# A change to a kernel

A Trainium2 kernel in Tile. Each change is traced through the code before it is run; then its result is given, and at the end why.

## The inputs

From the reference program:

~~~python
D_MODEL = 1024
BATCH = 1
SEQ = 512
DEPTH = 2
HEAD_DIM = 64
ROPE_THETA = 10000.0
NORM_EPS = 1e-6
PLE_DIM = 256
BLOCK = 128
A_HEADS = 8
IDX_HEADS = 8
IDX_DIM = 64
TOPK_MAX = 256
B_HEADS = 8
B_KV_HEADS = 2
B_WINDOW = 128
C_HEADS = 8
C_PATTERNS = ((128, 1), (512, 4), (2048, 16))
D_HEADS = 4
D_QK_DIM = 64
D_V_DIM = 128
A_WIDTH = A_HEADS * HEAD_DIM
B_WIDTH = B_HEADS * HEAD_DIM
C_WIDTH = C_HEADS * HEAD_DIM
D_WIDTH = D_HEADS * D_V_DIM
EVEN_SPLITS = (A_WIDTH, HEAD_DIM, HEAD_DIM, IDX_HEADS * IDX_DIM, IDX_DIM, IDX_HEADS, A_WIDTH,
               B_WIDTH, B_KV_HEADS * HEAD_DIM, B_KV_HEADS * HEAD_DIM, B_WIDTH)
ODD_SPLITS = (C_WIDTH, C_WIDTH, C_WIDTH, C_WIDTH,
              D_HEADS * 2 * D_QK_DIM, D_HEADS * 2 * D_QK_DIM, D_WIDTH, D_WIDTH)
kernel_name = 'hybrid_dsa_swa_dilated_diff_trunk'
~~~

The reference program's inputs, by name, type and shape:

~~~text
x: float32 [1, 512, 1024]
p: float32 [2, 1, 512, 256]
norm_gain: float32 [2, 1024]
w_in_even: float32 [1, 1024, 3016]
w_out_even: float32 [1, 1024, 1024]
a_q_gain: float32 [1, 64]
a_k_gain: float32 [1, 64]
idx_k_gain: float32 [1, 64]
b_q_gain: float32 [1, 64]
b_k_gain: float32 [1, 64]
b_sinks: float32 [1, 8]
w_in_odd: float32 [1, 1024, 4096]
w_out_odd: float32 [1, 1024, 1024]
c_q_gain: float32 [1, 64]
c_k_gain: float32 [1, 64]
d_q_gain: float32 [1, 64]
d_k_gain: float32 [1, 64]
d_lambda_q1: float32 [1, 64]
d_lambda_k1: float32 [1, 64]
d_lambda_q2: float32 [1, 64]
d_lambda_k2: float32 [1, 64]
d_subln_gain: float32 [1, 128]
ple_norm_gain: float32 [2, 1024]
w_ple_gate: float32 [2, 1024, 1024]
w_ple_proj: float32 [2, 256, 1024]
~~~

## The kernel

This version passes the check below. Lines that stand in the diff are not repeated here, as marked.

~~~python
import math
from contextlib import ExitStack
import numpy as np
import concourse.bass as bass
import concourse.tile as tile
from concourse import mybir
from concourse._compat import with_exitstack
F32 = mybir.dt.float32
F32R = mybir.dt.float32r
AF = mybir.ActivationFunctionType
ALU = mybir.AluOpType
AX = mybir.AxisListType
P = 128
T = 512
NT = T // P
D = 1024
NK = D // P
HD = 64
# ... lines 19 to 24 stand in the diff
EVEN = dict(aq=0, ak=512, av=576, iq=640, ik=1152, iw=1216, ag=1224, bq=1736, bk=2248, bv=2376, bg=2504)
ODD = dict(cq=0, ck=512, cv=1024, cg=1536, dq=2048, dk=2560, dv=3072, dg=3584)
@with_exitstack
def tile_trunk(ctx: ExitStack, tc: tile.TileContext, a: dict, out: bass.AP):
    nc = tc.nc
    PSUM = bass.MemoryType.PSUM
    const = ctx.enter_context(tc.tile_pool(name="const", bufs=1))
    sb = ctx.enter_context(tc.tile_pool(name="sb", bufs=2))
    ps = ctx.enter_context(tc.tile_pool(name="ps", bufs=1, space=PSUM))
    cnt = [0]
# ... lines 35 to 42 stand in the diff
        return ps.tile([P, 512], F32, name=uid("ob"), tag="ob", bufs=1)
    def slot(shape, dt=F32):
        return sb.tile(shape, dt, name=uid("slot"), tag="slot", bufs=5)
    def tmp(shape=(P, 512), tag="t", bufs=4, dt=F32):
        return sb.tile(list(shape), dt, name=uid(tag), tag=tag, bufs=bufs)
    def tiny(n, tag="tiny", bufs=8):
        return sb.tile([P, n], F32, name=uid(tag), tag=f"{tag}{n}", bufs=bufs)
    X = const.tile([P, NT, D], F32, name="X")
    xsrc = a["x"][0].rearrange("(t p) d -> p t d", p=P)
# ... lines 52 to 58 stand in the diff
    ident = const.tile([P, P], F32, name="ident")
    nc.sync.dma_start(out=ident, in_=a["c_ident"])
    cs = const.tile([P, NT, HD], F32, name="cs")
    nc.sync.dma_start(out=cs, in_=a["c_cos"].rearrange("(t p) d -> p t d", p=P))
    sn = const.tile([P, NT, HD], F32, name="sn")
    nc.sync.dma_start(out=sn, in_=a["c_sin"].rearrange("(t p) d -> p t d", p=P))
    mcausal = const.tile([P, T], F32, name="mcausal")
    nc.sync.dma_start(out=mcausal, in_=a["c_causal"])
    mhalf = const.tile([P, 8], F32, name="mhalf")
    nc.vector.memset(mhalf, -0.5)
    AT = const.tile([P, 2, NK, T], F32R, name="AT")
    Y = const.tile([P, NK, T], F32, name="Y")
    def hilo(hi, lo, src):
# ... lines 72 to 77 stand in the diff
            raw = sb.tile([P, 512], F32, name=uid("raw"), tag="raw", bufs=4)
            o = 0
            for src, w in parts:
                nc.sync.dma_start(out=raw[:, o:o + w], in_=src[kt * P:(kt + 1) * P, :])
                o += w
            w2 = sb.tile([P, 2, 512], F32R, name=uid("w2"), tag="w2", bufs=8)
# ... lines 84 to 89 stand in the diff
        act = AT if act is None else act
        banks = {}
        last = len(pieces) - 1
        def mms(t, i):
            kt, w2 = pieces[i]
            for c, (xa, wa) in enumerate(PASSES):
                nc.tensor.matmul(banks[t][:, :n], act[:, xa, kt, t * P:(t + 1) * P], w2[:, wa, :n],
                                 start=(i == 0 and c == 0), stop=(i == last and c == 2))
        if order == "kt":
            for t in tiles:
                banks[t] = mm_bank()
            for i in range(last + 1):
                for t in tiles:
                    mms(t, i)
            for t in tiles:
                evac(t, banks[t])
        else:
            for t in tiles:
                banks[t] = mm_bank()
# ... lines 109 to 115 stand in the diff
        for i, (kt, w2) in enumerate(pieces):
            for m in range(4):
# ... lines 118 to 128 stand in the diff
        rs = tiny(n)
        nc.gpsimd.tensor_tensor(out=rs, in0=e, in1=mhalf[:, :n], op=ALU.pow)
        return rs
    def norm_tile(t, g):
        h = sb.tile([P, D], F32, name=uid("h"), tag="h", bufs=1)
        ss = tiny(1)
        nc.scalar.activation(out=h, in_=X[:, t, :], func=AF.Square, scale=1.0 / 32.0, accum_out=ss)
        rs = rs_pow(ss, 1, EPS)
# ... lines 137 to 143 stand in the diff
            hs = slice(half * 4, half * 4 + 4)
            bv = b.rearrange("p (k n) -> p k n", k=4)
            hilo(AT[:, 0, hs, t * P:(t + 1) * P], AT[:, 1, hs, t * P:(t + 1) * P], bv)
    def rope_gain(src, qscale, name_bufs="tab"):
        tab = sb.tile([P, 2, NT, HD], F32, name=uid("tab"), tag="tab", bufs=4)
        g = sb.tile([P, 2, HD], F32, name=uid("gq"), tag="gq", bufs=2)
        nc.sync.dma_start(out=g[:, 0, :], in_=src.partition_broadcast(P))
        nc.sync.dma_start(out=g[:, 1, 0:32], in_=src[32:64].partition_broadcast(P))
        nc.sync.dma_start(out=g[:, 1, 32:64], in_=src[0:32].partition_broadcast(P))
        rope_table(tab[:, 0], tab[:, 1], g, qscale)
        return tab
    def rope_table(tc_, ts_, g, qscale):
        for tab, base, i in ((tc_, cs, 0), (ts_, sn, 1)):
            nc.vector.scalar_tensor_tensor(
                out=tab, in0=base, scalar=qscale,
                in1=g[:, i, :].unsqueeze(1).to_broadcast([P, NT, HD]), op0=ALU.mult, op1=ALU.mult)
    def rope(raw, nh, tabc, tabs, normed):
        if normed:
            sq = tmp()
            nc.scalar.activation(out=sq[:, :nh * HD], in_=raw, func=AF.Square)
            ss = tiny(nh)
            nc.vector.tensor_reduce(out=ss, in_=sq[:, :nh * HD].rearrange("p (h d) -> p h d", h=nh),
                                    axis=AX.X, op=ALU.add)
            rs = rs_pow(ss, nh, HD * EPS)
        else:
            rs = None
        t1 = tmp()
        t2 = tmp()
        nc.vector.tensor_tensor(out=t1[:, :nh * HD].rearrange("p (h d) -> p h d", h=nh),
                                in0=raw.rearrange("p (h d) -> p h d", h=nh), in1=tabc, op=ALU.mult)
        nc.vector.tensor_tensor(out=t2[:, :nh * HD].rearrange("p (h s d) -> p h s d", h=nh, s=2),
                                in0=raw.rearrange("p (h s d) -> p h s d", h=nh, s=2)[:, :, ::-1, :],
                                in1=tabs.rearrange("p h (s d) -> p h s d", s=2), op=ALU.mult)
        nc.vector.tensor_tensor(out=t1[:, :nh * HD], in0=t1[:, :nh * HD], in1=t2[:, :nh * HD], op=ALU.add)
        return t1, rs
    def head_evac(dst, tab, normed=True):
        def evac(t, bank):
            raw = tmp(tag="raww", bufs=2)
            nc.scalar.copy(out=raw, in_=bank)
            bc = [P, 8, HD]
            y, rs = rope(raw, 8, tab[0][:, t, :].unsqueeze(1).to_broadcast(bc),
                         tab[1][:, t, :].unsqueeze(1).to_broadcast(bc), normed)
            if normed:
# ... lines 187 to 211 stand in the diff
                mine = []
                for kb in range(nkb):
                    nc.tensor.transpose(b[:, o:o + P], prs[j][:, kb * P:(kb + 1) * P], ident)
                    mine.append(pt[:, o:o + P])
                    o += P
# ... lines 217 to 296 stand in the diff
                th = tmp()
                nc.scalar.activation(out=th, in_=bank, func=AF.Tanh, scale=0.5)
                nc.vector.scalar_tensor_tensor(out=th, in0=th, scalar=1.0, in1=pws[c][:, t, :],
                                               op0=ALU.add, op1=ALU.mult)
                xs = X[:, t, c * 512:(c + 1) * 512]
                nc.vector.scalar_tensor_tensor(out=xs, in0=th, scalar=0.5, in1=xs, op0=ALU.mult, op1=ALU.add)
# ... lines 303 to 309 stand in the diff
        norm_tile(t, gain)
    we = a["w_in_even"][0]
    def ecols(k):
        return cols(we, EVEN[k])
    iqT = slot([P, 4, T])
# ... lines 315 to 321 stand in the diff
        src = a[gname][0]
        nc.sync.dma_start(out=g[:, 0, :], in_=src.partition_broadcast(P))
        nc.sync.dma_start(out=g[:, 1, 0:32], in_=src[32:64].partition_broadcast(P))
        nc.sync.dma_start(out=g[:, 1, 32:64], in_=src[0:32].partition_broadcast(P))
        rope_table(ktab[:, 0, :, i, :], ktab[:, 1, :, i, :], g, sc)
    kTe = slot([P, 4, T])
    Ve = const.tile([P, NT, 200], F32, name="Ve")
    def small_evac(t, bank):
        raw = tmp(tag="raww", bufs=2)
        nc.scalar.copy(out=raw[:, :256], in_=bank[:, :256])
        nc.scalar.copy(out=Ve[:, t, :], in_=bank[:, 256:456])
        y, rs = rope(raw[:, :256], 4, ktab[:, 0, t], ktab[:, 1, t], True)
        z = tmp()
# ... lines 335 to 351 stand in the diff
            rel = tmp()
            nc.scalar.activation(out=rel[:, :n], in_=b[:, :n], func=AF.Relu)
            w = Ve[:, qb, 192 + h:193 + h]
            if h == 0:
                nc.vector.scalar_tensor_tensor(out=acc[:, :n], in0=rel[:, :n], scalar=w, in1=causal(qb),
                                               op0=ALU.mult, op1=ALU.subtract)
            else:
                nc.vector.scalar_tensor_tensor(out=acc[:, :n], in0=rel[:, :n], scalar=w, in1=acc[:, :n],
                                               op0=ALU.mult, op1=ALU.add)
        return acc
    def select(qb, acc):
        n = (qb + 1) * P
        for _ in range(TOPK // 8):
            m8 = tiny(8, tag="m8", bufs=2)
            nc.vector.max(out=m8, in_=acc[:, :n])
            nc.vector.match_replace(out=acc[:, :n], in_to_replace=m8, in_values=acc[:, :n], imm_value=GONE)
        nc.vector.tensor_scalar(out=acc[:, :n], in0=acc[:, :n], scalar1=0.5 * GONE, scalar2=BIG,
                                op0=ALU.is_gt, op1=ALU.mult)
        return acc
    tab_bq = rope_gain(a["b_q_gain"][0], -1.0)
    tab_aq = rope_gain(a["a_q_gain"][0], -1.0)
    mwin = sb.tile([P, T], F32, name="mwin", tag="mk2", bufs=1)
    nc.sync.dma_start(out=mwin[:, :256], in_=a["c_window"])
# ... lines 375 to 421 stand in the diff
    def ocols(k):
        return cols(wd, ODD[k])
    tab_ck = rope_gain(a["c_k_gain"][0], 8.0)
    tab_cq = rope_gain(a["c_q_gain"][0], -1.0)
    tab_dk = rope_gain(a["d_k_gain"][0], 8.0)
    tab_dq = rope_gain(a["d_q_gain"][0], -1.0)
    mdil = sb.tile([P, T], F32, name="mdil", tag="mk2", bufs=1)
    nc.sync.dma_start(out=mdil, in_=a["c_dilated"])
    lq = tmp((P, 4, HD))
    for i, k in enumerate(("d_lambda_q1", "d_lambda_k1", "d_lambda_q2", "d_lambda_k2")):
        nc.sync.dma_start(out=lq[:, i, :], in_=a[k][0].partition_broadcast(P))
    lqv = lq.rearrange("p (u v) d -> p u v d", u=2)
    nc.vector.tensor_tensor(out=lqv[:, :, 0, :], in0=lqv[:, :, 0, :], in1=lqv[:, :, 1, :], op=ALU.mult)
    ld = const.tile([P, 2], F32, name="ld")
    nc.vector.tensor_reduce(out=ld, in_=lqv[:, :, 0, :], axis=AX.X, op=ALU.add)
    nc.scalar.activation(out=ld, in_=ld, func=AF.Exp)
    neglam = const.tile([P, 1], F32, name="neglam")
    nc.vector.tensor_tensor(out=neglam, in0=ld[:, 1:2], in1=ld[:, 0:1], op=ALU.subtract)
# ... lines 440 to 446 stand in the diff
        return evac
    ckT = slot([P, 4, T])
# ... lines 449 to 457 stand in the diff
    def attend_d(qb):
# ... lines 459 to 511 stand in the diff
    dkT = slot([P, 4, T])
    proj_tok(wdk, head_evac(dkT, (tab_dk[:, 0], tab_dk[:, 1])))
    wdv = weights(ocols("dv"), range(NK))
# ... lines 515 to 558 stand in the diff
    ang = np.arange(T, dtype=np.float32)[:, None] * inv[None, :].astype(np.float32)
    cos, sin = np.cos(ang).astype(np.float32), np.sin(ang).astype(np.float32)
    p = np.arange(P)[:, None]
    c = np.arange(T)[None, :]
    delta = 3 * P + p - c
    causal = np.where(delta >= 0, 0.0, BIG).astype(np.float32)
    mult = (delta <= 128).astype(np.int64) + (delta % 4 == 0) + (delta % 16 == 0)
    ok = (delta >= 0) & (mult > 0)
    dilated = np.where(ok, -np.log(np.maximum(mult, 1)), BIG).astype(np.float32)
    dist = p + P - np.arange(2 * P)[None, :]
    window = np.where((dist >= 0) & (dist < 128), 0.0, BIG).astype(np.float32)
    return {
        "c_ident": np.eye(P, dtype=np.float32),
        "c_cos": np.ascontiguousarray(np.concatenate([cos, cos], axis=1)),
        "c_sin": np.ascontiguousarray(np.concatenate([-sin, sin], axis=1)),
        "c_causal": causal,
        "c_dilated": dilated,
        "c_window": window,
    }
def kernel(**inputs):
    import concourse.bacc as bacc
    from concourse.bass_utils import run_bass_kernel_spmd
    nc = bacc.Bacc("TRN2", target_bir_lowering=False, num_devices=1)
    host = {k: np.ascontiguousarray(v) for k, v in inputs.items()}
    host.update(_constants())
    arrays, aps = {}, {}
    for name, arr in host.items():
        arrays[f"in_{name}_dram"] = arr
        aps[name] = nc.dram_tensor(f"in_{name}_dram", arr.shape, mybir.dt.from_np(arr.dtype), kind="ExternalInput").ap()
    out = nc.dram_tensor("out_0_dram", (1, T, D), F32, kind="ExternalOutput").ap()
    with tile.TileContext(nc) as tc:
        tile_trunk(tc, aps, out)
    r = run_bass_kernel_spmd(nc, [arrays], core_ids=[0])
    return r.results[0]["out_0_dram"]
~~~

## The check

Each version is built for the chip and then run in the instruction-level simulator with its race detector on. The run must end, and the outputs must be finite and agree with the reference within bounds. A version can fail by a data race, a semaphore race, a deadlock, NaN or inf, wrong values, a read of memory that it has not written, or a refusal by the build. The simulator fills memory that was never written with NaN and refuses most reads of bytes that still belong to an earlier tile. Tile gives a tile its slot at its first write; tiles of one tag take their slots in the order in which the code first writes them, while other ready work may be reordered; a deadlock over slots is found when the kernel is built.

## Change 1, to the kernel above

~~~diff
--- before.py
+++ after.py
@@ -19,6 +19,7 @@
 EPS = 1e-6
 BIG = 1.0e30
 GONE = -3.0e38
+BOOST = 300
 TOPK = 128
 IDX_SCALE = 512.0 ** -0.5
 LAMBDA_INIT = 0.8 - 0.6 * math.exp(-0.3)
@@ -35,8 +36,10 @@
     def uid(s):
         cnt[0] += 1
         return f"{s}{cnt[0]}"
-    def st_bank():
-        return ps.tile([P, 512], F32, name=uid("st"), tag="st", bufs=3)
+    def s_bank():
+        return ps.tile([P, 512], F32, name=uid("sk"), tag="sk", bufs=2)
+    def t_bank():
+        return ps.tile([P, 512], F32, name=uid("tk"), tag="tk", bufs=1)
     def mm_bank():
         return ps.tile([P, 512], F32, name=uid("mm"), tag="mm", bufs=4)
     def o_bank():
@@ -52,7 +55,7 @@
     for t in range(NT):
         nc.sync.dma_start(out=X[:, t, :], in_=xsrc[:, t, :])
     def gain_tile(src):
-        g = sb.tile([P, D], F32, name=uid("gain"), tag="gain", bufs=2)
+        g = sb.tile([P, D], F32, name=uid("gain"), tag="gain", bufs=1)
         nc.sync.dma_start(out=g, in_=src.partition_broadcast(P))
         return g
     gain = gain_tile(a["norm_gain"][0])
@@ -72,6 +75,9 @@
         nc.scalar.copy(out=hi, in_=src)
         nc.vector.tensor_tensor(out=lo, in0=src, in1=hi.bitcast(F32), op=ALU.subtract)
     def weights(parts, kts):
+        with tc.high_priority(offset=BOOST):
+            return weights_(parts, kts)
+    def weights_(parts, kts):
         pieces = []
         n = sum(w for _, w in parts)
         for kt in kts:
@@ -84,6 +90,7 @@
             hilo(w2[:, 0, :n], w2[:, 1, :n], raw[:, :n])
             pieces.append((kt, w2))
         return pieces, n
+    gated = {}
     PASSES = ((0, 0), (0, 1), (1, 0))
     def proj_tok(pieces_n, evac, tiles=range(NT), order="kt", act=None):
         pieces, n = pieces_n
@@ -109,7 +116,7 @@
                 for i in range(last + 1):
                     mms(t, i)
                 evac(t, banks[t])
-    def proj_gate(pieces_n, y0):
+    def proj_gate(pieces_n, y0, done):
         pieces, n = pieces_n
         banks = [mm_bank() for _ in range(4)]
         last = len(pieces) - 1
@@ -118,11 +125,20 @@
                 for c, (xa, wa) in enumerate(PASSES):
                     nc.tensor.matmul(banks[m], w2[:, wa, m * P:(m + 1) * P], AT[:, xa, kt, :],
                                      start=(i == 0 and c == 0), stop=(i == last and c == 2))
+        d = done * P
         for m in range(4):
+            y = Y[:, y0 + m, :]
             th = tmp()
             nc.scalar.activation(out=th, in_=banks[m], func=AF.Tanh, scale=0.5)
-            nc.vector.scalar_tensor_tensor(out=Y[:, y0 + m, :], in0=th, scalar=1.0, in1=banks[m],
-                                           op0=ALU.add, op1=ALU.mult)
+            if done:
+                nc.vector.scalar_tensor_tensor(out=th[:, :d], in0=th[:, :d], scalar=1.0, in1=banks[m][:, :d],
+                                               op0=ALU.add, op1=ALU.mult)
+            if done < NT:
+                nc.vector.scalar_tensor_tensor(out=y[:, d:], in0=th[:, d:], scalar=1.0, in1=banks[m][:, d:],
+                                               op0=ALU.add, op1=ALU.mult)
+            if done:
+                nc.vector.tensor_tensor(out=y[:, :d], in0=y[:, :d], in1=th[:, :d], op=ALU.mult)
+        gated[y0] = True
     def rs_pow(ss, n, eps):
         e = tiny(n)
         nc.gpsimd.tensor_scalar(out=e, in0=ss, scalar1=1.0, scalar2=eps, op0=ALU.mult, op1=ALU.add)
@@ -137,7 +153,7 @@
         nc.vector.scalar_tensor_tensor(out=h, in0=X[:, t, :], scalar=rs[:, 0:1], in1=g,
                                        op0=ALU.mult, op1=ALU.mult)
         for half in range(2):
-            b = st_bank()
+            b = t_bank()
             for i in range(4):
                 kt = half * 4 + i
                 nc.tensor.transpose(b[:, i * P:(i + 1) * P], h[:, kt * P:(kt + 1) * P], ident)
@@ -187,25 +203,23 @@
                 nc.vector.tensor_tensor(out=y.rearrange("p (h d) -> p h d", h=8),
                                         in0=y.rearrange("p (h d) -> p h d", h=8),
                                         in1=rs.unsqueeze(2).to_broadcast(bc), op=ALU.mult)
-            b = st_bank()
+            b = t_bank()
             for i in range(4):
                 nc.tensor.transpose(b[:, i * P:(i + 1) * P], y[:, i * P:(i + 1) * P], ident)
             nc.scalar.copy(out=dst[:, :, t * P:(t + 1) * P], in_=b.rearrange("p (k n) -> p k n", k=4))
         return evac
-    def exp_rows(bank, o, n, mask, init):
-        pr = sb.tile([P, 512], F32, name=uid("pr"), tag="pr", bufs=4)
-        nm = tiny(1, tag="nm")
+    def exp_rows(bank, o, n, mask, init, nm, den):
+        pr = sb.tile([P, 512], F32, name=uid("pr"), tag="pr", bufs=6)
         nc.vector.tensor_tensor_reduce(out=pr[:, :n], in0=bank[:, o:o + n], in1=mask, scale=1.0,
                                        scalar=init, op0=ALU.add, op1=ALU.min, accum_out=nm)
-        den = tiny(1, tag="den")
-        nc.scalar.activation(out=pr[:, :n], in_=pr[:, :n], func=AF.Exp, scale=-1.0, bias=nm[:, 0:1],
+        nc.scalar.activation(out=pr[:, :n], in_=pr[:, :n], func=AF.Exp, scale=-1.0, bias=nm,
                              accum_out=den)
-        return pr, nm, den
+        return pr
     def probs_t(prs, nkb):
         outs = []
         groups = [[0, 1]] if nkb * len(prs) <= 4 and len(prs) == 2 else [[j] for j in range(len(prs))]
         for grp in groups:
-            b = st_bank()
+            b = t_bank()
             o = 0
             pt = sb.tile([P, 512], F32, name=uid("pt"), tag="pt", bufs=2)
             for j in grp:
@@ -217,80 +231,88 @@
                 outs.append(mine)
             nc.scalar.copy(out=pt[:, :o], in_=b[:, :o])
         return outs
+    def scores(qT, kT, p, qb, key0, n, hk):
+        outs = []
+        for j in range(2):
+            if j == 0 or n > 256:
+                bank = s_bank()
+                off = 0
+            else:
+                off = n
+            rows = slice(64 * j, 64 * j + 64)
+            nc.tensor.matmul(bank[:, off:off + n], qT[rows, p, qb * P:(qb + 1) * P],
+                             kT(hk + j)[rows, key0 * P:key0 * P + n], start=True, stop=True)
+            outs.append((bank, off))
+        return outs
     def attend(qb, key0, qT, kT, V, mask, y0, sink=None):
         nkb = qb + 1 - key0
         n = nkb * P
         ob = o_bank()
         for p in range(4):
             prs = []
+            nm = tiny(2, tag="nm")
+            den = tiny(2, tag="den")
+            for j, (bank, off) in enumerate(scores(qT, kT, p, qb, key0, n, 2 * p)):
+                h = 2 * p + j
+                init = 3.0e38 if sink is None else sink[0][:, h:h + 1]
+                prs.append(exp_rows(bank, off, n, mask[:, :n], init, nm[:, j:j + 1], den[:, j:j + 1]))
+            if sink is not None:
+                es = tiny(2, tag="es")
+                nc.vector.tensor_tensor(out=es, in0=nm, in1=sink[1][:, 2 * p:2 * p + 2], op=ALU.add)
+                nc.scalar.activation(out=es, in_=es, func=AF.Exp)
+                nc.vector.tensor_tensor(out=den, in0=den, in1=es, op=ALU.add)
+            r = tiny(2, tag="r")
+            nc.vector.reciprocal(out=r, in_=den)
             for j in range(2):
-                h = 2 * p + j
-                if j == 0 or n > 256:
-                    sbk = st_bank()
-                    off = 0
-                else:
-                    off = n
-                rows = slice(64 * j, 64 * j + 64)
-                nc.tensor.matmul(sbk[:, off:off + n], qT[rows, p, qb * P:(qb + 1) * P],
-                                 kT(h)[rows, key0 * P:(qb + 1) * P], start=True, stop=True)
-                init = 3.0e38 if sink is None else sink[0][:, h:h + 1]
-                pr, nm, den = exp_rows(sbk, off, n, mask[:, :n], init)
-                if sink is not None:
-                    es = tiny(1, tag="es")
-                    nc.scalar.activation(out=es, in_=nm, func=AF.Exp, bias=sink[1][:, h:h + 1], scale=1.0)
-                    nc.vector.tensor_tensor(out=den, in0=den, in1=es, op=ALU.add)
-                r = tiny(1, tag="r")
-                nc.vector.reciprocal(out=r, in_=den)
-                nc.vector.tensor_scalar(out=pr[:, :n], in0=pr[:, :n], scalar1=r[:, 0:1], scalar2=None,
+                nc.vector.tensor_scalar(out=prs[j][:, :n], in0=prs[j][:, :n], scalar1=r[:, j:j + 1], scalar2=None,
                                         op0=ALU.mult)
-                prs.append(pr)
             pts = probs_t(prs, nkb)
             for kb in range(nkb):
                 for j in range(2):
                     nc.tensor.matmul(ob[64 * j:64 * j + 64, p * P:(p + 1) * P], V(2 * p + j, key0 + kb),
                                      pts[j][kb], start=(kb == 0), stop=(kb == nkb - 1))
+        put_y(y0, qb, ob, 0.5)
+    def put_y(y0, qb, bank, scale):
         ys = Y[:, y0:y0 + 4, qb * P:(qb + 1) * P]
-        nc.vector.scalar_tensor_tensor(out=ys, in0=ob.rearrange("p (k n) -> p k n", k=4), scalar=0.5, in1=ys,
-                                       op0=ALU.mult, op1=ALU.mult)
-    def split_y(y0, t):
-        ts_ = slice(t * P, (t + 1) * P)
-        hilo(AT[:, 0, y0:y0 + 4, ts_], AT[:, 1, y0:y0 + 4, ts_], Y[:, y0:y0 + 4, ts_])
+        bv = bank.rearrange("p (k n) -> p k n", k=4)
+        if gated.get(y0):
+            nc.vector.scalar_tensor_tensor(out=ys, in0=bv, scalar=scale, in1=ys, op0=ALU.mult, op1=ALU.mult)
+        else:
+            nc.scalar.activation(out=ys, in_=bv, func=AF.Copy, scale=scale)
+    def split_y(m):
+        hilo(AT[:, 0, m, :], AT[:, 1, m, :], Y[:, m, :])
     def add_x(col):
         def evac(t, bank):
             nc.vector.tensor_tensor(out=X[:, t, col:col + 512], in0=X[:, t, col:col + 512], in1=bank, op=ALU.add)
         return evac
-    def ple_proj(layer):
+    def ple_pT(layer):
         pT = slot([P, 2, 2, T], F32R)
         for t in range(NT):
             pt_ = tmp()
             nc.sync.dma_start(out=pt_[:, :256], in_=a["p"][layer, 0, t * P:(t + 1) * P, :])
-            b = st_bank()
+            b = t_bank()
             for i in range(2):
                 nc.tensor.transpose(b[:, i * P:(i + 1) * P], pt_[:, i * P:(i + 1) * P], ident)
             bv = b[:, :256].rearrange("p (k n) -> p k n", k=2)
             hilo(pT[:, 0, :, t * P:(t + 1) * P], pT[:, 1, :, t * P:(t + 1) * P], bv)
-        pws = []
-        for c in range(2):
-            pw = slot([P, NT, 512])
-            wp = weights([(a["w_ple_proj"][layer][:, c * 512:(c + 1) * 512], 512)], range(2))
-            def evac(t, bank, pw=pw):
-                nc.scalar.copy(out=pw[:, t, :], in_=bank)
-            proj_tok(wp, evac, act=pT)
-            pws.append(pw)
-        return pws
+        return pT
+    def ple_half(layer, pT, c):
+        pw = slot([P, NT, 512])
+        wp = weights([(a["w_ple_proj"][layer][:, c * 512:(c + 1) * 512], 512)], range(2))
+        def evac(t, bank):
+            nc.scalar.copy(out=pw[:, t, :], in_=bank)
+        proj_tok(wp, evac, act=pT)
+        return pw
     def cols(w, o, n=512):
         return [(w[:, o:o + n], n)]
-    def finish_layer(layer, wout, pws, next_gain, last):
-        pg = gain_tile(a["ple_norm_gain"][layer])
+    def out_half(wout, y0, order):
         for c in range(2):
-            w = weights(cols(wout, c * 512), range(4))
+            w = weights(cols(wout, c * 512), range(y0, y0 + 4))
             if c == 0:
-                for t in range(NT):
-                    split_y(0, t)
-            proj_tok(w, add_x(c * 512), order="kt" if c == 0 else "tok")
-        for t in range(NT):
-            norm_tile(t, pg)
-        ng = None if last else gain_tile(next_gain)
+                for m in range(y0, y0 + 4):
+                    split_y(m)
+            proj_tok(w, add_x(c * 512), order="kt" if c == 0 else order)
+    def ple(layer, pws, last):
         for c in range(2):
             w = weights(cols(a["w_ple_gate"][layer], c * 512), range(NK))
             def evac(t, bank, c=c):
@@ -303,7 +325,6 @@
                 if last:
                     nc.sync.dma_start(out=out[0, t * P:(t + 1) * P, c * 512:(c + 1) * 512], in_=xs)
             proj_tok(w, evac, order="tok")
-        return ng
     def causal(qb):
         return mcausal[:, (3 - qb) * P:]
     for t in range(NT):
@@ -315,7 +336,7 @@
     proj_tok(weights(ecols("iq"), range(NK)), head_evac(iqT, (cs, sn), normed=False), order="tok")
     wsmall = weights([(we[:, EVEN[k]:EVEN[k] + n], n) for k, n in
                       (("ak", 64), ("ik", 64), ("bk", 128), ("av", 64), ("bv", 128), ("iw", 8))], range(NK))
-    ktab = slot([P, 2, NT, 4, HD])
+    ktab = Y[:, 0:4, :].rearrange("p a (b h d) -> p (a b) h d", b=2, h=4).rearrange("p (u t) h d -> p u t h d", u=2)
     for i, (gname, sc) in enumerate((("a_k_gain", 8.0), ("idx_k_gain", 8.0 * IDX_SCALE), ("b_k_gain", 8.0),
                                      ("b_k_gain", 8.0))):
         g = sb.tile([P, 2, HD], F32, name=uid("gq"), tag="gq", bufs=2)
@@ -335,17 +356,16 @@
         nc.vector.tensor_tensor(out=z.rearrange("p (h u d) -> p h u d", h=4, u=2),
                                 in0=y[:, :256].rearrange("p (h d) -> p h d", h=4).unsqueeze(2).to_broadcast([P, 4, 2, HD]),
                                 in1=rs.unsqueeze(2).unsqueeze(3).to_broadcast([P, 4, 2, HD]), op=ALU.mult)
-        b = st_bank()
+        b = t_bank()
         for i in range(4):
             nc.tensor.transpose(b[:, i * P:(i + 1) * P], z[:, i * P:(i + 1) * P], ident)
         nc.scalar.copy(out=kTe[:, :, t * P:(t + 1) * P], in_=b.rearrange("p (k n) -> p k n", k=4))
     proj_tok(wsmall, small_evac, order="kt")
-    masksA = {}
     def index(qb):
         n = (qb + 1) * P
         acc = sb.tile([P, 512], F32, name=uid("acc"), tag="acc", bufs=3)
         for h in range(8):
-            b = st_bank()
+            b = t_bank()
             rows = slice(64 * (h % 2), 64 * (h % 2) + 64)
             nc.tensor.matmul(b[:, :n], iqT[rows, h // 2, qb * P:(qb + 1) * P], kTe[rows, 1, :n],
                              start=True, stop=True)
@@ -375,47 +395,42 @@
     sink = const.tile([P, 2, 8], F32, name="sink")
     nc.sync.dma_start(out=sink[:, 1, :], in_=a["b_sinks"][0].partition_broadcast(P))
     nc.vector.tensor_scalar(out=sink[:, 0, :], in0=sink[:, 1, :], scalar1=-1.0, scalar2=None, op0=ALU.mult)
-    wbq = weights(ecols("bq"), range(NK))
-    bqT = slot([P, 4, T])
-    proj_tok(wbq, head_evac(bqT, (tab_bq[:, 0], tab_bq[:, 1])))
-    masksA[0] = causal(0)
-    acc = index(1)
-    masksA[1] = select(1, acc)
-    proj_gate(weights(ecols("bg"), range(NK)), 4)
-    aqT = slot([P, 4, T])
-    waq = weights(ecols("aq"), range(NK))
     def attend_b(qb):
         k0 = max(0, qb - 1)
         attend(qb, k0, bqT, lambda h: kTe[:, 2 + h // 4, :], lambda h, kb: Ve[:, kb, 64 + 64 * (h // 4):128 + 64 * (h // 4)],
                mwin[:, 0:256] if qb else mwin[:, 128:256], 4, sink=(sink[:, 0, :], sink[:, 1, :]))
     def attend_a(qb, mask):
         attend(qb, 0, aqT, lambda h: kTe[:, 0, :], lambda h, kb: Ve[:, kb, 0:64], mask, 0)
+    wbq = weights(ecols("bq"), range(NK))
+    mA = [causal(0)] + [select(qb, index(qb)) for qb in (1, 2, 3)]
+    bqT = slot([P, 4, T])
+    proj_tok(wbq, head_evac(bqT, (tab_bq[:, 0], tab_bq[:, 1])))
+    waq = weights(ecols("aq"), range(NK))
     attend_b(0)
     attend_b(1)
+    aqT = slot([P, 4, T])
     proj_tok(waq, head_evac(aqT, (tab_aq[:, 0], tab_aq[:, 1])))
-    wag = weights(ecols("ag"), range(NK))
-    acc = index(2)
-    m2 = select(2, acc)
+    wbg = weights(ecols("bg"), range(NK))
     attend_b(2)
     attend_b(3)
-    proj_gate(wag, 0)
-    attend_a(0, masksA[0])
-    attend_a(1, masksA[1])
-    acc = index(3)
-    m3 = select(3, acc)
-    attend_a(2, m2[:, :384])
-    def first_half(wout):
-        for c in range(2):
-            w = weights(cols(wout, c * 512), range(4, 8))
-            if c == 0:
-                for t in range(NT):
-                    split_y(4, t)
-            proj_tok(w, add_x(c * 512))
+    attend_a(0, mA[0])
+    attend_a(1, mA[1])
+    proj_gate(wbg, 4, 4)
+    wag = weights(ecols("ag"), range(NK))
+    attend_a(2, mA[2])
+    proj_gate(wag, 0, 3)
     wo = a["w_out_even"][0]
-    first_half(wo)
-    attend_a(3, m3[:, :512])
-    pws = ple_proj(0)
-    gain = finish_layer(0, wo, pws, a["norm_gain"][1], False)
+    attend_a(3, mA[3])
+    out_half(wo, 4, "kt")
+    pT = ple_pT(0)
+    pw0 = ple_half(0, pT, 0)
+    pw1 = ple_half(0, pT, 1)
+    pg = gain_tile(a["ple_norm_gain"][0])
+    out_half(wo, 0, "tok")
+    for t in range(NT):
+        norm_tile(t, pg)
+    gain = gain_tile(a["norm_gain"][1])
+    ple(0, (pw0, pw1), False)
     for t in range(NT):
         norm_tile(t, gain)
     wd = a["w_in_odd"][0]
@@ -440,7 +455,7 @@
     nc.vector.tensor_scalar(out=neglam, in0=neglam, scalar1=-LAMBDA_INIT, scalar2=None, op0=ALU.add)
     subg = const.tile([P, 1], F32, name="subg")
     nc.sync.dma_start(out=subg, in_=a["d_subln_gain"][0].rearrange("(p o) -> p o", o=1))
-    nc.vector.tensor_scalar(out=subg, in0=subg, scalar1=0.5 * (1.0 - LAMBDA_INIT), scalar2=None, op0=ALU.mult)
+    nc.vector.tensor_scalar(out=subg, in0=subg, scalar1=0.5 * (1.0 - LAMBDA_INIT) * 128.0 ** 0.5, scalar2=None, op0=ALU.mult)
     def v_evac(dst):
         def evac(t, bank):
             nc.scalar.copy(out=dst[:, t, :], in_=bank)
@@ -449,9 +464,6 @@
     proj_tok(weights(ocols("ck"), range(NK)), head_evac(ckT, (tab_ck[:, 0], tab_ck[:, 1])), order="tok")
     cV = slot([P, NT, 512])
     proj_tok(weights(ocols("cv"), range(NK)), v_evac(cV))
-    cqT = slot([P, 4, T])
-    proj_tok(weights(ocols("cq"), range(NK)), head_evac(cqT, (tab_cq[:, 0], tab_cq[:, 1])))
-    proj_gate(weights(ocols("cg"), range(NK)), 0)
     def attend_c(qb):
         attend(qb, 0, cqT, lambda h: ckT[:, h // 2, :], lambda h, kb: cV[:, kb, h * HD:(h + 1) * HD],
                mdil[:, (3 - qb) * P:], 0)
@@ -459,53 +471,39 @@
         nkb = qb + 1
         n = nkb * P
         ob = o_bank()
-        dens = []
+        rr = tiny(8, tag="rr", bufs=3)
         for h in range(4):
-            prs = []
-            den = tiny(2, tag="dd")
-            for c in range(2):
-                if c == 0 or n > 256:
-                    sbk = st_bank()
-                    off = 0
-                else:
-                    off = n
-                rows = slice(64 * c, 64 * c + 64)
-                nc.tensor.matmul(sbk[:, off:off + n], dqT[rows, h, qb * P:(qb + 1) * P], dkT[rows, h, :n],
-                                 start=True, stop=True)
-                pr, nm, dn = exp_rows(sbk, off, n, causal(qb), 3.0e38)
-                prs.append((pr, dn))
-            (p1, d1), (p2, d2) = prs
-            r = tiny(2, tag="rr")
-            nc.vector.reciprocal(out=r[:, 0:1], in_=d1)
-            nc.vector.reciprocal(out=r[:, 1:2], in_=d2)
+            nm = tiny(2, tag="nm")
+            den = tiny(2, tag="den")
+            p1, p2 = [exp_rows(bank, off, n, causal(qb)[:, :n], 3.0e38, nm[:, j:j + 1], den[:, j:j + 1])
+                      for j, (bank, off) in enumerate(scores(dqT, lambda x: dkT[:, x // 2, :], h, qb, 0, n, 2 * h))]
+            nc.vector.reciprocal(out=rr[:, 2 * h:2 * h + 2], in_=den)
             kap = tiny(1, tag="kap")
-            nc.vector.scalar_tensor_tensor(out=kap, in0=d1, scalar=neglam[:, 0:1], in1=r[:, 1:2],
-                                           op0=ALU.mult, op1=ALU.mult)
+            nc.vector.scalar_tensor_tensor(out=kap, in0=den[:, 0:1], scalar=neglam[:, 0:1],
+                                           in1=rr[:, 2 * h + 1:2 * h + 2], op0=ALU.mult, op1=ALU.mult)
             nc.vector.scalar_tensor_tensor(out=p1[:, :n], in0=p2[:, :n], scalar=kap[:, 0:1], in1=p1[:, :n],
                                            op0=ALU.mult, op1=ALU.add)
-            dens.append(r)
             pts = probs_t([p1], nkb)[0]
             for kb in range(nkb):
                 nc.tensor.matmul(ob[:, h * P:(h + 1) * P], pts[kb], dV[:, kb, h * P:(h + 1) * P],
                                  start=(kb == 0), stop=(kb == nkb - 1))
+        ss = tiny(4, tag="ss4")
         od = tmp()
         for h in range(4):
-            nc.scalar.activation(out=od[:, h * P:(h + 1) * P], in_=ob[:, h * P:(h + 1) * P], func=AF.Copy,
-                                 scale=dens[h][:, 0:1])
-        ss = tiny(4, tag="ss4")
-        sq = tmp()
-        for h in range(4):
-            nc.scalar.activation(out=sq[:, h * P:(h + 1) * P], in_=od[:, h * P:(h + 1) * P], func=AF.Square,
-                                 scale=128.0 ** -0.5, accum_out=ss[:, h:h + 1])
-        rs = rs_pow(ss, 4, EPS)
-        nc.vector.tensor_tensor(out=od.rearrange("p (h d) -> p h d", h=4), in0=od.rearrange("p (h d) -> p h d", h=4),
+            nc.scalar.activation(out=od[:, h * P:(h + 1) * P], in_=ob[:, h * P:(h + 1) * P], func=AF.Square,
+                                 scale=rr[:, 2 * h:2 * h + 1], accum_out=ss[:, h:h + 1])
+        rs = rs_pow(ss, 4, 128 * EPS)
+        nc.vector.tensor_tensor(out=rs, in0=rs, in1=rr.rearrange("p (h c) -> p h c", c=2)[:, :, 0], op=ALU.mult)
+        nc.vector.tensor_tensor(out=od.rearrange("p (h d) -> p h d", h=4), in0=ob.rearrange("p (h d) -> p h d", h=4),
                                 in1=rs.unsqueeze(2).to_broadcast([P, 4, P]), op=ALU.mult)
-        b = st_bank()
+        b = t_bank()
         for h in range(4):
             nc.tensor.transpose(b[:, h * P:(h + 1) * P], od[:, h * P:(h + 1) * P], ident)
-        ys = Y[:, 4:8, qb * P:(qb + 1) * P]
-        nc.vector.scalar_tensor_tensor(out=ys, in0=b.rearrange("p (k n) -> p k n", k=4), scalar=subg[:, 0:1], in1=ys,
-                                       op0=ALU.mult, op1=ALU.mult)
+        put_y(4, qb, b, subg[:, 0:1])
+    wcq = weights(ocols("cq"), range(NK))
+    gated.clear()
+    cqT = slot([P, 4, T])
+    proj_tok(wcq, head_evac(cqT, (tab_cq[:, 0], tab_cq[:, 1])))
     wdk = weights(ocols("dk"), range(NK))
     attend_c(0)
     attend_c(1)
@@ -515,44 +513,27 @@
     attend_c(2)
     dV = slot([P, NT, 512])
     proj_tok(wdv, v_evac(dV))
-    wdg = weights(ocols("dg"), range(NK))
+    wcg = weights(ocols("cg"), range(NK))
     attend_c(3)
-    proj_gate(wdg, 4)
+    proj_gate(wcg, 0, 4)
     dqT = slot([P, 4, T])
     proj_tok(weights(ocols("dq"), range(NK)), head_evac(dqT, (tab_dq[:, 0], tab_dq[:, 1])))
+    wdg = weights(ocols("dg"), range(NK))
     wo = a["w_out_odd"][0]
     attend_d(0)
     attend_d(1)
-    def c_half():
-        for c in range(2):
-            w = weights(cols(wo, c * 512), range(4))
-            if c == 0:
-                for t in range(NT):
-                    split_y(0, t)
-            proj_tok(w, add_x(c * 512))
-    c_half()
     attend_d(2)
+    proj_gate(wdg, 4, 3)
     attend_d(3)
-    pws = ple_proj(1)
+    out_half(wo, 0, "kt")
+    pT = ple_pT(1)
+    pw0 = ple_half(1, pT, 0)
+    pw1 = ple_half(1, pT, 1)
     pg = gain_tile(a["ple_norm_gain"][1])
-    for c in range(2):
-        w = weights(cols(wo, c * 512), range(4, 8))
-        if c == 0:
-            for t in range(NT):
-                split_y(4, t)
-        proj_tok(w, add_x(c * 512), order="kt" if c == 0 else "tok")
+    out_half(wo, 4, "tok")
     for t in range(NT):
         norm_tile(t, pg)
-    for c in range(2):
-        w = weights(cols(a["w_ple_gate"][1], c * 512), range(NK))
-        def evac(t, bank, c=c):
-            th = tmp()
-            nc.scalar.activation(out=th, in_=bank, func=AF.Tanh, scale=0.5)
-            nc.vector.scalar_tensor_tensor(out=th, in0=th, scalar=1.0, in1=pws[c][:, t, :], op0=ALU.add, op1=ALU.mult)
-            xs = X[:, t, c * 512:(c + 1) * 512]
-            nc.vector.scalar_tensor_tensor(out=xs, in0=th, scalar=0.5, in1=xs, op0=ALU.mult, op1=ALU.add)
-            nc.sync.dma_start(out=out[0, t * P:(t + 1) * P, c * 512:(c + 1) * 512], in_=xs)
-        proj_tok(w, evac, order="tok")
+    ple(1, (pw0, pw1), True)
 def _constants():
     half = HD // 2
     inv = np.float32(10000.0) ** (-np.arange(half, dtype=np.float32) / np.float32(half))
~~~

### Trace

1. The diff, in order.
 - `BOOST` is new.
 - `st` (3 banks) becomes `sk` (2) and `tk` (1).
 - `gain` goes from 2 bufs to 1.
 - `weights` wraps `weights_` in a priority block.
 - `proj_gate` takes `done`, and a `gated` dict is new.
 - `exp_rows` takes `nm` and `den` columns, and `pr` goes from 4 to 6 bufs.
 - `scores` and `put_y` are new, and `split_y` goes by feature row.
 - `ple_pT`, `ple_half`, `out_half` and `ple` replace `ple_proj` and `finish_layer`.
 - `ktab` moves into `Y[:, 0:4, :]`.
 - All three `select` calls move ahead of the bq projection, and both layers are reordered.
 - `subg` gains `128.0 ** 0.5`, and `attend_d` normalises straight from `ob`.

2. PSUM and SBUF space. PSUM is sk 2 + tk 1 + mm 4 + ob 1 = 8 banks, as before. In SBUF, `gain` gives back 1024*4 = 4096 bytes and `pr` takes 2*512*4 = 4096. In the tiny tags, `dd2` goes away, `rr` drops to 3 buffers, and the two-column tiles fall under the same 32-byte padding. The sum does not grow.

3. Do old names survive? `st_bank` was used in norm, head, probs, attend, ple, small, index and attend_d; each now says `t_bank` or goes through `scores`. `masksA`, `ple_proj` and `finish_layer` have no caller left. `mA` is built before `attend_a(0, mA[0])`, and `attend_b` and `attend_a` read `bqT` and `aqT` only when called, each after the one it reads is bound.

4. `slot`, 5 buffers, in first-write order: iqT, kTe, bqT, aqT, pT. Then pw0 takes iqT's slot (last read in `index(3)`), and pw1, ckT, cV, cqT, dkT and dV take slots whose holders are last read earlier: bqT (in `attend_b(3)`), kTe and aqT (in `attend_a(3)`), pT, pw0 and pw1. dqT takes one of the slots of ckT, cV and cqT, last read in `attend_c(3)`, which stands before it. The second pT, pw0 and pw1 take the other two of those and the slot of dkT or dqT; both are last read in `attend_d(3)`, also earlier. No tile needs a slot that a later reader still holds.

5. Other tags. `gain`: `pg` is written after the opening `norm_tile` calls, the next `gain` after `norm_tile(t, pg)`, so one buffer serves. `acc`: three live masks, 3 buffers. `w2`: 8 pieces, and each `weights` of 8 is consumed before the next call; `out_half` uses 4 at a time. `sk`: a pair needs at most two banks. `tk`: each user copies out before the next tile's first write. Could boosted loads close a cycle? First writes in one tag keep code order, and in code order every holder is released without needing a later tile.

6. `ktab` in Y: [P,4,512] splits to b=2, h=4, d=64; a has stride 512 and b 256, so (a b) is a regular run of 8 and then u=2, t=4. `rope_table(ktab[:, 0, :, i, :], ...)` writes i=0..3 for all t, so `ktab[:, 0, t]` is written. The first other write to Y[:,0:4] is `attend_a(0)`, after `small_evac`. Tile's tracked access history covers that reuse.

7. Gate before or after? Even, y0=4: `gated` is empty, so four `attend_b` calls write 0.5*ob. `proj_gate(wbg, 4, 4)` has d=512, skips the `done < NT` branch and multiplies all of y. y0=0: three `attend_a` calls write 0..383; `proj_gate(wag, 0, 3)` writes y[384:] and multiplies y[:384]; then `attend_a(3)` finds `gated` set and multiplies. `gated.clear()` precedes `attend_c(0)`. The odd layer follows the same pattern with 4 and 3. Every product is applied once, and no unwritten Y is read.

8. Softmax. nm and den columns j=0,1 are both written before the two-column reads. `es` is exp(nm + sink), equal to the removed biased Exp. `scores` slices keys `key0 * P` to `key0*P + n`, the same end as `(qb + 1) * P`. For D, `hk + j` is 2h or 2h+1, and `x // 2` gives h.

9. `attend_d`: ss is now 128 times the mean, `128 * EPS` matches, so rs is smaller by sqrt(128), which `subg` restores. `rr` columns 2h hold 1/d1; kap is d1*neglam/d2 as before. Square's junk output in `od` is overwritten by the product. Each Vector instruction with a bank has just one PSUM tensor input, GpSimd gets only SBUF, and `AF.Copy` with a `[P,1]` scale was already used by the removed lines.

10. AT reuse: `out_half(wo, 4, "kt")` writes rows 4..7 after `proj_gate(wag, 0, 3)`, the last projection from AT. In the odd layer all of q, k, v and gates stand before `out_half(wo, 0, "kt")`. The halves use rows y0 to y0+3 both in `split_y` and in the weights.

11. Bank sharing in `scores`. With n<=256, j=0 writes `bank[:, 0:n]` from rows 0..63 and j=1 writes `bank[:, n:2n]` from rows 64..127, e.g. `attend_b(1)`: columns 0..255 and 256..511. Formerly `exp_rows` read the bank between them, so the second matmul was held behind the Vector read; now they are adjacent on TensorE. Are they ordered? The Trainium skill's PSUM page says that different row tiles cannot access one bank at the same time and that software must keep them apart; nothing printed puts a wait here. On silicon this is an open hazard. Both instructions stand on one in-order queue, and the Trainium skill's TensorE page says matmuls start and end in program order, though overlapping across row groups. The columns are disjoint, and each matmul has `start=True, stop=True`, so clearing the other's bits loses no data. In an in-order simulation the values come out right; whether the race detector treats two row tiles on one queue as a conflict is not shown.

12. Readers of that shared bank: `exp_rows` for j=0 now follows both matmuls. Tile serializes a same-bank pair of two engines within a tensor, so the read for j=0 cannot overlap the j=1 write, and the next pair that takes this bank waits for the bank's release.

13. Weighing. Slots, gating, algebra and lifetimes close. The riskiest new access is the pair of adjacent score matmuls from two row tiles into one `sk` bank. It would appear as a PSUM conflict if the check models that overlap; queue order and `start=True, stop=True` on disjoint columns close it for values. The forecast is a pass, with a bank conflict as the main alternative.

Verdict before the run: it passes the check (chance of passing: 66 in 100).

### Result

The version failed with a data race.

~~~text
PsumBankConflict: PSUM bank conflict (core 0): PE WRITE(sk299_1227) and the earlier PE WRITE(sk299_1227) both use PSUM bank 6, partitions 0-31, and nothing orders them: the earlier instruction is PE instruction #436 and engine PE is only synchronized with PE instructions through #431. PSUM collision: two Tensor Engine matmuls from different row tiles (stationary operands at SBUF partitions 0 and 64, tiling mode 64x128) write the same PSUM bank quadrant (partitions 0-127 and 0-127) without ordering. The PE array runs different row tiles of one tiling mode concurrently; on trn2 this is NRT error 1004 (PSUM_COLLISION) at 4 or more fp32 columns per matmul and silently wrong sums at 1-2 columns.
Prior Instruction I-1228 :  PE Matmult wait:S[Activation_49]>=98 out=[dt.float32@sk299_1227_set:[[512, 128], [1, 128]]] in=[dt.float32@slot83_468_set+1024:[[2048, 64], [1, 128]], dt.float32@slot243_995_set:[[2048, 64], [1, 128]]] start_tensor_calc=True stop_tensor_calc=True tile_size=(64, 128) tile_position=(0, 0) 
Current Instruction I-1229 :  PE Matmult out=[dt.float32@sk299_1227_set+128:[[512, 128], [1, 128]]] in=[dt.float32@slot83_468_set+132096:[[2048, 64], [1, 128]], dt.float32@slot243_995_set+131072:[[2048, 64], [1, 128]]] start_tensor_calc=True stop_tensor_calc=True tile_size=(64, 128) tile_position=(64, 0) 
~~~

## Trying a fix

Step 11 found this fault. I-1228 and I-1229 are the `scores` pair of `attend_b(0)`, p=0: columns 0 and 128 of bank 6, stationary partitions 0 and 64. Queue order left #436 unordered. Here each row tile of the pair gets its own bank; `sk` already has two.

~~~diff
--- before.py
+++ after.py
@@ -235,9 +235,6 @@
         outs = []
         for j in range(2):
-            if j == 0 or n > 256:
-                bank = s_bank()
-                off = 0
-            else:
-                off = n
+            bank = s_bank()
+            off = 0
             rows = slice(64 * j, 64 * j + 64)
             nc.tensor.matmul(bank[:, off:off + n], qT[rows, p, qb * P:(qb + 1) * P],
~~~

Each score matmul now writes its own `sk` tile, and two live tiles never share a bank. A reused bank waits for the `exp_rows` read that followed its earlier matmul. A pair takes both buffers, as pairs with n above 256 already did, so PSUM stays at 8 banks. `ob` mixes only column tiles, and `index` has one matmul per `tk` tile. The remaining risk is a later fault that this early race hid. Chance of passing: 85 in 100.

The patched version passed the check.

The pass confirms that one `sk` bank per score matmul clears the reported conflict and that no further fault stands behind it in the simulator; the patched version was not run on a chip. The patch cures the fault. It gives up the packing of two score blocks into one bank for n up to 256, so such a pair now holds both `sk` buffers and the next pair cannot start in a second, free bank.

## Why change 1 failed

The deciding rule is in the Trainium skill's PSUM page: two row tiles may not write one bank and quadrant at the same time, and software must keep them apart.

The kernel before the change shared a bank too, but `exp_rows` stood between the two matmuls. The second one waited for that Vector read, which itself followed the first matmul. Gathering both matmuls in `scores` removed the wait.

A run on the chip is at risk too, since each of these matmuls writes at least 128 fp32 columns.

The trace in hindsight. Step 11 found the pair, the lost Vector read and the rule, then let it go for values with "matmuls start and end in program order" and disjoint columns under `start=True, stop=True`. In-order start and end does not exclude overlap, as that same step says, and the collision is by bank and quadrant, so disjoint columns do not help. Whether the detector models it was left open, although the check names a race detector and the PSUM page reports measured errors for two row tiles writing one bank and quadrant.

Step 13 repeated this as the closing line and forecast a pass. What would have shown the fault is already in step 11: no printed wait, rows 0..63 against 64..127, one bank. Step 12 holds for the readers but does not bear on the two writes.

To carry over. When a change brings together two matmuls of one tiling mode whose operands start at different row tiles, check that they do not write the same PSUM bank and quadrant, or that a wait or an explicit drain still separates them; neither queue order nor disjoint columns is enough.
